# A change to a kernel

A Trainium2 kernel in raw Bass. Each change is traced through the code before it is run; then its result is given, and at the end why.

## The inputs

From the reference program:

~~~python
D_MODEL = 1024
BATCH = 1
SEQ = 256
DEPTH = 2
N_MIXERS = 2
N_GLA_LAYERS = (DEPTH + 1) // 2
N_ATTN_LAYERS = DEPTH // 2
GRID_W = 64
GLA_HEADS = 4
GLA_KEY_DIM = D_MODEL // 2
GLA_VAL_DIM = D_MODEL
GLA_DK = GLA_KEY_DIM // GLA_HEADS
GLA_DV = GLA_VAL_DIM // GLA_HEADS
GLA_GATE_RANK = 16
GLA_GATE_NORMALIZER = 16.0
GLA_CHUNK = 64
GLA_IN_DIM = 2 * GLA_KEY_DIM + 2 * GLA_VAL_DIM + 2 * GLA_GATE_RANK
ATTN_HEAD_DIM = 128
ATTN_Q_HEADS = D_MODEL // ATTN_HEAD_DIM
ATTN_KV_HEADS = 2
ATTN_GROUP = ATTN_Q_HEADS // ATTN_KV_HEADS
ATTN_QKV_DIM = (ATTN_Q_HEADS + 2 * ATTN_KV_HEADS) * ATTN_HEAD_DIM
QUERY_BLOCK = 128
ROPE_THETA = 10000.0
ROPE_PAIRS_PER_AXIS = ATTN_HEAD_DIM // 4
D_FF = 2816
CONV_WIDTH = 3
NORM_EPS = 1e-6
N_A = (DEPTH + 1) // 2
N_B = DEPTH // 2
WIDTH = 3 * D_MODEL // 2
LRU_HEADS = 12
LRU_BLOCK = WIDTH // LRU_HEADS
CONV_A = 4
CONV_B = 3
LRU_C = 8.0
_drawn_inputs = setup_inputs
def setup_inputs(seed=0):
    out = dict(first_inputs(seed))
    for name, value in second_inputs(seed + 1).items():
        if name != "x":
            out[name + "_2"] = value
    return out
def setup_inputs(seed=0):
    import zlib
    import numpy as np
    out = dict(_drawn_inputs(seed))
    spreads = {}
    factors = {'norm_mix': 3.498,
     'norm_ffn': 4.679,
     'gla_norm': 7.648,
     'attn_q_norm': 8.0,
     'attn_k_norm': 8.0,
     'ffn_b_conv': 4.774,
     'norm_g_2': 3.184,
     'a_conv_b_2': 9.587,
     'a_gate_b_2': 33.029,
     'final_g_2': 8.026}
    for name, (base, spread) in spreads.items():
        noise = np.random.default_rng([zlib.crc32(name.encode()), seed]).standard_normal(out[name].shape)
        drawn = base * np.exp(spread * noise) if base else spread * noise
        out[name] = __import__('jax').numpy.asarray(drawn.astype(out[name].dtype))
    for name, factor in factors.items():
        out[name] = (out[name] * factor).astype(out[name].dtype)
    return out
~~~

## The kernel

This version passes the check below. Parts that the changes do not touch are left out, as marked.

~~~python
import math
from contextlib import ExitStack
import numpy as np
import concourse.bass as bass
from concourse import mybir
P = 128
D = 1024
S = 256
T = S // P
KC = D // P
EPS = 1e-6
GLA_HEADS, GLA_DK, GLA_DV, GLA_RANK, CHUNK = 4, 128, 256, 16, 64
GLA_KEYS = GLA_HEADS * GLA_DK
# ... lines 14 to 24 left out
LRU_ITERS = LRU_HEADS // 2
# ... lines 26 to 32 left out
U_LRU = U_FFN[1] + FFN_UNITS
U_SC = U_LRU + 3 * LRU_ITERS
UNITS = U_SC + 3 * SC_ITERS
def sc_half(u):
    n = u - U_SC
# ... lines 38 to 42 left out
C_LCONV = C_GB + 2 * GLA_HEADS
# ... lines 44 to 49 left out
def generations():
    g, f, first, full = 0, 0, {}, {}
    stages = [("rank", 1, 1), ("q", 2, 0), ("k", 2, 0), ("z", 0, 4),
              ("att", 2 * GLA_HEADS, 2 * GLA_HEADS), ("o", 0, 2 * T), ("ffn0", 0, 0),
# ... lines 54 to 56 left out
        first[name], full[name] = g, f + 1
# ... lines 58 to 60 left out
def lru_plan():
# ... lines 62 to 67 left out
    assert u == U_SC
# ... lines 69 to 75 left out
def sc_unit(e, k):
    return up_unit(U_SC, e, k) - (e == SC_ITERS - 1)
# ... lines 78 to 96 left out
RANKS = COPIES * 2 * GLA_RANK
STEP_FFN = [0, FFN_ITERS]
STEP_LRU = 2 * FFN_ITERS
STEP_SC = STEP_LRU + LRU_ITERS + 1
SUM_FFN = [0, 2 * FFN_ITERS - 1]
SUM_SC = 2 * (2 * FFN_ITERS - 1)
RMS = {"mix0": 0, "gla": 2, "k": 4, "q": 5}
ROOTS = ["ffn0", "mix1", "ffn1", "lru", "sc", "final"]
SUMS = {"mix0": 0, "gla": 4, "ffn0": 6, "mix1": 10, "ffn1": 14, "lru": 18, "sc": 22, "final": 26}
class Chain:
    def __init__(self, eng, sem):
        self.eng, self.sem, self.n, self.per, self.i = eng, sem, 0, 0, 0
    def mark(self, ins):
        ins.then_inc(self.sem, 1)
        self.n += 1
    def wait(self):
        self.eng.wait_ge(self.sem, self.n + self.per * self.i)
    def enter(self, per, i):
        self.per, self.i, self.start = per, i, self.n
    def leave(self, trips):
        assert self.n - self.start == self.per, (self.n - self.start, self.per)
        self.n, self.per, self.i = self.start + self.per * trips, 0, 0
def two_block_kernel(nc, x_in, stream, par_in, row_in, wr_in, gup_in, gatew_in, rope_in, out):
    f32, f32r, u32 = mybir.dt.float32, mybir.dt.float32r, mybir.dt.uint32
    ALU, ACT, AX = mybir.AluOpType, mybir.ActivationFunctionType, mybir.AxisListType
    ctx = ExitStack()
    with ctx:
        def sem(name):
            return ctx.enter_context(nc.semaphore(name))
        top = (nc.sbuf_base + 63) // 64 * 64
        def put(name, shape, dt=f32, at=None):
            nonlocal top
            offset = top if at is None else at
            if at is None:
                top += (4 * int(np.prod(shape[1:])) + 63) // 64 * 64
            return nc.alloc_sbuf_tensor_at(name, shape, dt, offset=offset)
        raw = put("raw", [P, RAW, UNIT])
        w_hi = put("w_hi", [P, RING, UNIT], f32r)
        w_lo = put("w_lo", [P, RING, UNIT], f32r)
        x = put("x", [P, T, D])
        hh = put("hh", [P, KC, 2, S], f32r)
        h_hi, h_lo = hh[:, :, 0, :], hh[:, :, 1, :]
        par = put("par", [P, N_PAR])
        row = put("row", [P, N_ROW])
        wr = put("wr", [P, KC, 2 * GLA_RANK])
        gup = put("gup", [RANKS, 2, GLA_KEYS], f32r)
        rope = put("rope", [P, T, 2, HD])
        ident = put("ident", [P, P])
        causal = put("causal", [P, T, P])
        chunk_on = put("chunk_on", [P, S])
        power = put("power", [P, 20])
        rt = put("rt", [RANKS, S], f32r)
        half_mean = put("half_mean", [P, T])
        root = put("root", [P, (T + 1) * len(ROOTS)])
        stat, mean, rstd = (put(n, [P, 20]) for n in ("stat", "mean", "rstd"))
        sp4, sp8, lam_e, lam_s, lam_q, lam_p = (put(n, [P, LRU_HEADS]) for n in ("sp4", "sp8", "lam_e", "lam_s", "lam_q", "lam_p"))
        xn_at = top
        xn = put("xn", [P, T, D])
        a_hi = put("a_hi", [P, 2, 2, S], f32r)
        a_lo = put("a_lo", [P, 2, 2, S], f32r)
        stage_at = top
        gatew_at = nc.sbuf_usable_end // 64 * 64 - 4 * LRU_HEADS * 2 * P
        gatew = put("gatew", [P, LRU_HEADS, 2 * P], at=gatew_at)
        def stage(at, end, *buffers):
            made = []
            for name, shape in buffers:
                made.append(put(name, shape, at=at))
                at += (4 * int(np.prod(shape[1:])) + 31) // 32 * 32
            assert at <= end, (buffers[0][0], at - end)
            return made
        sbuf_end = nc.sbuf_usable_end
        v, qT, kT, la = stage(stage_at, sbuf_end, ("v", [P, T, D]), ("qT", [P, GLA_HEADS, S]),
                              ("kT", [P, GLA_HEADS, S]), ("la", [P, 2, GLA_HEADS, S]))
        wr_hi = put("wr_hi", [P, KC, RANKS], f32r, at=stage_at)
        wr_lo = put("wr_lo", [P, KC, RANKS], f32r, at=stage_at + 4 * KC * RANKS)
        gup_raw = put("gup_raw", [RANKS, 2, GLA_KEYS], at=stage_at + 4 * (T * D + 2 * GLA_HEADS * S))
        lt, = stage(xn_at, stage_at, ("lt", [P, 2, GLA_HEADS, S]))
        ep, en, ed, dd, qd, ki, kd, qt, kt = stage(
            xn_at, stage_at, *((n, [P, 2, S]) for n in ("ep", "en", "ed", "dd", "qd", "ki", "kd")),
            ("qt", [P, 2, P]), ("kt", [P, 2, P]))
        sg = put("sg", [P, T, D], at=xn_at + 4 * T * D)
        cacc, sgl, actf, usum = stage(stage_at, gatew_at, ("cacc", [P, 2, 2, S]), ("sgl", [P, 2, S]), ("actf", [P, 2, S]),
                                      ("usum", [P, 2, 2, S]))
        qT2, qr, kv, kr, kT2, nb, sm, mx, early = stage(
            stage_at, sbuf_end, ("qT2", [P, Q_HEADS, S]), ("qr", [P, T, D]), ("kv", [P, T, 2 * KV_HEADS * HD]),
            ("kr", [P, T, KV_HEADS * HD]), ("kT2", [P, KV_HEADS, S]),
            ("nb", [P, 2, 2]), ("sm", [P, 2, 2]), ("mx", [P, 2, 2]), ("early", [P, 1]))
        tabs, rtmp = stage(xn_at + 8 * D, stage_at, ("tabs", [P, 2, 2, T, HD]), ("rtmp", [P, D]))
        sq = put("sq", [P, D], at=xn_at)
        pt = put("pt", [P, 2, 2, S], at=xn_at)
        kn = put("kn", [P, T, KV_HEADS * HD], at=xn_at + 4 * D + 2 * D)
        pm = put("pm", [P, 2, 2, S], at=xn_at + 4 * D)
        xc, gg, rg, ig, ug, iu = stage(stage_at, gatew_at, *((n, [P, 2, S]) for n in ("xc", "gg", "rg", "ig", "ug", "iu")))
        xb, sgate, su, aa = stage(xn_at, xn_at + 4 * T * D, *((n, [P, 2, S]) for n in ("xb", "sgate", "su", "aa")))
        yy, actl = ig, iu
        pp, ct, sgs, ys, acts = stage(stage_at, gatew_at, *((n, [P, S]) for n in ("pp", "ct", "sgs", "ys", "acts")))
        ring = ctx.enter_context(nc.psum_tensor("ring", [P, 4, 512], f32))
        acc = ctx.enter_context(nc.psum_tensor("acc", [P, T, D], f32))
        x_loaded = [sem(f"x_loaded{t}") for t in range(T)]
        consts_loaded, gatew_loaded = sem("consts_loaded"), sem("gatew_loaded")
        rows_loaded = sem("rows_loaded")
        bank_done = sem("bank_done")
        half_added = sem("half_added")
        gup_loaded, gup_hi_ready, gup_ready = (sem(n) for n in ("gup_loaded", "gup_hi_ready", "gup_ready"))
        wr_hi_ready, wr_lo_ready = sem("wr_hi_ready"), sem("wr_lo_ready")
        raw_loaded = [sem(f"raw_loaded{s}") for s in range(RAW)]
        hi_split = sem("hi_split")
        lo_split = sem("lo_split")
        used = sem("used")
        filled = sem("filled")
        ring_free = sem("ring_free")
        acc_free = [sem(f"acc_free{t}") for t in range(T)]
        sumsq = sem("sumsq")
        head_sumsq = sem("head_sumsq")
        rms_ready = sem("rms_ready")
        half_ready, root_ready, inverse_ready = sem("half_ready"), sem("root_ready"), sem("inverse_ready")
        final_inverse, weighted = sem("final_inverse"), sem("weighted")
        xn_ready = sem("xn_ready")
        xn_front = sem("xn_front")
        x_turned = sem("x_turned")
        h_front = sem("h_front")
        h_hi_ready = sem("h_hi_ready")
        h_lo_ready = sem("h_lo_ready")
        heads_hi_ready = sem("heads_hi_ready")
        made = sem("made")
        tables_ready = sem("tables_ready")
        z_read = sem("z_read")
        z_abs, soft_ready, scan_ready = sem("z_abs"), sem("soft_ready"), sem("scan_ready")
        dd_ready, exps_ready, prod_ready = sem("dd_ready"), sem("exps_ready"), sem("prod_ready")
        v_ready, sg_ready = sem("v_ready"), sem("sg_ready")
        taps_ready = sem("taps_ready")
        gate_ready = sem("gate_ready")
        act_ready = sem("act_ready")
        a_hi_ready, a_lo_ready = sem("a_hi_ready"), sem("a_lo_ready")
        q_tile = sem("q_tile")
        q_read = sem("q_read")
        sq_ready, roped = sem("sq_ready"), sem("roped")
        k_turned, kT_taken, q_turned, qT_taken = (sem(n) for n in ("k_turned", "kT_taken", "q_turned", "qT_taken"))
        qT_front = sem("qT_front")
        nb_ready, exp_ready = sem("nb_ready"), sem("exp_ready")
        scores_ready = sem("scores_ready")
        probs_ready = sem("probs_ready")
        probs_turned = sem("probs_turned")
        pt_ready = sem("pt_ready")
        o_ready, o_free = sem("o_ready"), sem("o_free")
        lam_ready, sp4_ready = sem("lam_ready"), sem("sp4_ready")
        ri_ready, tanh_ready, decay_ready, sqrt_ready = (sem(n) for n in ("ri_ready", "tanh_ready", "decay_ready", "sqrt_ready"))
        cross_ready, summed = sem("cross_ready"), sem("summed")
        ffn_conv = sem("ffn_conv")
        pp_ready = sem("pp_ready")
        branch_free = sem("branch_free")
        conv_ready = sem("conv_ready")
        gate_free = sem("gate_free")
        branch_crossed, gate_crossed, gate_summed = sem("branch_crossed"), sem("gate_crossed"), sem("gate_summed")
        branch_used = sem("branch_used")
        out_ready, out_stored = [sem(f"out_ready{n}") for n in range(2 * T)], sem("out_stored")
        act_own, dve_own, pool_own = sem("act_own"), sem("dve_own"), sem("pool_own")
# ... lines 254 to 273 left out
        def _(sp):
# ... lines 275 to 304 left out
            loads(first, U_SC + 2)
            with sp.Fori(0, SC_ITERS - 3) as i:
                for k in range(RAW):
                    sp.wait_ge(lo_split, RAW * i + U_SC + 2 + k - RAW + 1)
                    load(U_SC + 2 + k, i, half=k == 2)
            for u in range(U_SC + 2 + RAW * (SC_ITERS - 3), UNITS):
                sp.wait_ge(lo_split, u - RAW + 1)
                load(u, half=sc_half(u))
            for t, half in ((0, 1), (0, 0), (1, 1), (1, 0)):
                at = slice(half * 512, (half + 1) * 512)
# ... lines 315 to 318 left out
        def _(pool):
# ... lines 320 to 326 left out
            own.mark(nc.gpsimd.memset(chunk_on[:, :], 1.0))
# ... lines 328 to 330 left out
            nc.gpsimd.affine_select(out=chunk_on[:, :].rearrange("p (c n) -> p c n", n=CHUNK),
                                    in_=chunk_on[:, :].rearrange("p (c n) -> p c n", n=CHUNK),
                                    compare_op=ALU.is_gt, fill=0.0, base=0,
                                    pattern=[[0, S // CHUNK], [1, CHUNK]], channel_multiplier=0).then_inc(made, 1)
            def rms(first, n, width, by=1.0):
                own.mark(nc.gpsimd.tensor_scalar(mean[:, first:first + n], stat[:, first:first + n],
                                                 by / width, by * EPS, ALU.mult, ALU.add))
# ... lines 338 to 340 left out
            def rms_of_x(name):
                for t in range(T):
                    pool.wait_ge(sumsq, SUMS[name] + 2 * t + 1)
                    part = nc.gpsimd.tensor_scalar(half_mean[:, t:t + 1], stat[:, 2 * t:2 * t + 1], EPS, None, ALU.add)
# ... lines 345 to 350 left out
                    own.mark(nc.gpsimd.tensor_tensor(mean[:, t:t + 1], stat[:, 2 * t + 1:2 * t + 2], half_mean[:, t:t + 1], ALU.add))
# ... lines 352 to 356 left out
            for t in range(T):
                pool.wait_ge(sumsq, SUMS["gla"] + t + 1)
                rms(GLA_HEADS * t, GLA_HEADS, GLA_DV)
# ... lines 360 to 383 left out
        def _(act):
            own = Chain(act, act_own)
            def split(u, i=0, half=False):
                n = UNIT // 2 if half else UNIT
                act.wait_ge(raw_loaded[u % RAW], 16 * (u // RAW + 1) + 16 * (RING // RAW) * i)
                if u >= RING:
                    act.wait_ge(used, u - RING + 1 + RING * i)
                nc.scalar.activation(w_hi[:, u % RING, 0:n], raw[:, u % RAW, 0:n], ACT.Copy).then_inc(hi_split, 1)
# ... lines 392 to 394 left out
            def sums(t, name, halves=(0, 1)):
                for half in halves:
                    if name != "mix0":
                        act.wait_ge(*((half_added, T * LAYERS.index(name) + t + 1), (acc_free[t], FREED[name]))[half])
                    at = slice(half * 512, (half + 1) * 512)
# ... lines 400 to 460 left out
            for d in range(2):
                for b in range(2):
                    act.wait_ge(filled, FULL["z"] + 2 * d + b)
                    for k in range(2):
                        h = 2 * b + k
                        c = C_GB + GLA_HEADS * d + h
                        last = nc.scalar.activation(lt[:, d, h, :], z_of(d, h), ACT.Abs, bias=par[:, c:c + 1])
# ... lines 468 to 471 left out
            for d in range(2):
                own.mark(nc.scalar.activation(lt[:, d, :, :], lt[:, d, :, :], ACT.Exp, scale=-1.0))
            own.wait()
            for d in range(2):
                nc.scalar.activation(lt[:, d, :, :], lt[:, d, :, :], ACT.Ln, bias=1.0).then_inc(soft_ready, 1)
            for u in range(5, 9):
                split(u)
            def exps(h):
# ... lines 480 to 482 left out
                nc.scalar.activation(ep[:, :, :], la[:, :, h, :], ACT.Exp, scale=1.0 / GATE_NORM).then_inc(exps_ready, 1)
                nc.scalar.activation(en[:, :, :], la[:, :, h, :], ACT.Exp, scale=-1.0 / GATE_NORM).then_inc(exps_ready, 1)
                nc.scalar.activation(ed[:, :, :], dd[:, :, :], ACT.Exp, scale=1.0 / GATE_NORM).then_inc(exps_ready, 1)
# ... lines 486 to 490 left out
            for h in range(1, GLA_HEADS):
# ... lines 492 to 498 left out
            for t in range(T):
                if t == 1:
                    split(16)
                for h in range(GLA_HEADS):
                    if h % 2 == 0:
                        act.wait_ge(filled, FULL["o"] + 2 * t + h // 2)
                    c = GLA_HEADS * t + h
                    last = nc.scalar.activation(xn[:, t, h * GLA_DV:(h + 1) * GLA_DV], o_of(t, h), ACT.Square, accum_out=stat[:, c:c + 1])
                    own.mark(last) if h < GLA_HEADS - 1 else last.then_inc(sumsq, 1)
# ... lines 508 to 565 left out
            def squares(t, half):
# ... lines 567 to 575 left out
                at = slice(half * 512, (half + 1) * 512)
# ... lines 577 to 675 left out
                own.wait()
                if e == 0:
                    act.wait_ge(sp4_ready, 1)
                for k in range(2):
                    h = 2 * e + k
                    nc.scalar.activation(ug[:, k, :], rg[:, k, :], ACT.Tanh, scale=sp4[:, h:h + 1]).then_inc(tanh_ready, 1)
            def lru_taps(j):
                if j:
                    act.wait_ge(branch_used, j)
                act.wait_ge(branch_free, j + 1)
                for k in range(2):
                    c = C_LCONV + 5 * (2 * j + k)
                    last = nc.scalar.activation(xc[:, k, :], xb[:, k, :], ACT.Identity,
                                                scale=par[:, c + 3:c + 4], bias=par[:, c + 4:c + 5])
                last.then_inc(taps_ready, 1)
            def decays(e):
                for k in range(2):
                    h = 2 * e + k
                    nc.scalar.activation(aa[:, k, :], rg[:, k, :], ACT.Exp, scale=sp8[:, h:h + 1]).then_inc(decay_ready, 1)
            def roots(e, parts=(slice(0, 2),)):
                act.wait_ge(tanh_ready, 2 * e + 2)
                for k in parts:
                    nc.scalar.activation(su[:, k, :], ug[:, k, :], ACT.Sqrt).then_inc(sqrt_ready, 1)
            def gated(j):
                act.wait_ge(used, LRU_UNIT["g", j] + 1)
                if j == 0:
                    nc.scalar.activation(gg[:, :, :], ring[:, 2:4, S:2 * S], ACT.Copy).then_inc(gate_crossed, 1)
                    act.wait_ge(gate_summed, 1)
                    gate = gg[:, :, :]
                else:
                    act.wait_ge(gate_free, j)
                    gate = ring[:, GATE_BANK, :].rearrange("p (k s) -> p k s", k=2)
                nc.scalar.activation(sgate[:, :, :], gate, ACT.Sigmoid).then_inc(gate_ready, 1)
            def act_high(e):
                act.wait_ge(act_ready, STEP_LRU + e + 1)
                act.wait_ge(used, LRU_UNIT["d", e - 2] + 1 if e >= 2 else U_LRU)
                nc.scalar.activation(a_hi[:, e % 2, :, :], actl[:, :, :], ACT.Copy).then_inc(a_hi_ready, 1)
            for j in range(LRU_ITERS):
                e, plan = j - 1, LRU_AHEAD[j]
                branch_taken(j)
                if j:
                    gates(e)
                    tanhs(e)
                lru_taps(j)
                if j:
                    decays(e)
                    roots(e)
                if j < 2:
                    gated(j)
                for u in plan[0]:
                    split(u)
                if j >= 2:
                    gated(j)
                for u in plan[1]:
                    split(u)
                if j == LRU_ITERS - 1:
                    last_gates(j)
                elif j:
                    act_high(e)
                for u in plan[2]:
                    split(u)
            e = LRU_ITERS - 1
            tanhs(e)
            decays(e)
            roots(e, (0, 1))
            for plan in LRU_AHEAD[LRU_ITERS]:
                for u in plan:
                    split(u)
            for k in range(2):
                act.wait_ge(act_ready, STEP_LRU + e + k + 1)
                if k == 0:
                    act.wait_ge(used, LRU_UNIT["d", e - 2] + 1)
                nc.scalar.activation(a_hi[:, e % 2, k, :], actl[:, k, :], ACT.Copy).then_inc(a_hi_ready, 1)
# ... lines 749 to 758 stand in the diff
                nc.scalar.activation(ct[:, :], pp[:, :], ACT.Identity, scale=par[:, bass.ds(c + 2, 1)], bias=0.0).then_inc(taps_ready, 1)
                if first:
                    split(U_SC + 5 + 3 * e, i, half=sc_half(U_SC + 5 + 3 * e))
                if splits:
                    crossed(sc_unit(e, 1) + 1 + 6 * i, 1)
                    act.wait_ge(summed, SUM_SC + 2 * e + 2 + 4 * i)
                    gate = usum[:, 1, 1, :]
                else:
                    act.wait_ge(used, sc_unit(e, 1) + 1)
                    gate = ring[:, 2, S:2 * S]
                nc.scalar.activation(sgs[:, :], gate, ACT.Silu).then_inc(gate_ready, 1)
                act.wait_ge(act_ready, STEP_SC + e + 1 + 2 * i)
                if splits:
                    act.wait_ge(used, U_SC + 3 * e - 1 + 6 * i)
                nc.scalar.activation(a_hi[:, e % 2, 0 if splits else 1, :], acts[:, :], ACT.Copy).then_inc(a_hi_ready, 1)
                for k in range(1, splits):
                    split(U_SC + 5 + 3 * e + k, i, half=sc_half(U_SC + 5 + 3 * e + k))
            sc_step(0, first=True)
            with act.Fori(0, (SC_ITERS - 6) // 2) as i:
                for e in (1, 2):
                    sc_step(e, i)
            for e in range(SC_ITERS - 5, SC_ITERS - 2):
                sc_step(e)
            sc_step(SC_ITERS - 2, splits=1)
            sc_step(SC_ITERS - 1, splits=0)
            root_table("final")
            def scaled(t, half):
                at = slice(half * 512, (half + 1) * 512)
                act.wait_ge(final_inverse, t + 1)
                act.wait_ge(weighted, T * t + 1)
                nc.scalar.activation(xn[:, t, at], xn[:, t, at], ACT.Copy, scale=rstd[:, t:t + 1]).then_inc(out_ready[2 * t + half], 1)
            sums(0, "final")
            rooted("final", 0)
            sums(1, "final", (0,))
            scaled(0, 0)
            sums(1, "final", (1,))
            rooted("final", 1)
            scaled(1, 0)
        @block.vector
        def _(dve):
            own = Chain(dve, dve_own)
            def split(u, i=0, half=False):
                n = UNIT // 2 if half else UNIT
                dve.wait_ge(hi_split, u + 1 + RING * i)
                nc.vector.tensor_tensor(w_lo[:, u % RING, 0:n], raw[:, u % RAW, 0:n], w_hi[:, u % RING, 0:n].bitcast(f32),
                                        ALU.subtract).then_inc(lo_split, 1)
            def split_half(u, half):
                at = slice(half * UNIT // 2, (half + 1) * UNIT // 2)
                dve.wait_ge(hi_split, u + 1)
                last = nc.vector.tensor_tensor(w_lo[:, u % RING, at], raw[:, u % RAW, at], w_hi[:, u % RING, at].bitcast(f32), ALU.subtract)
                own.mark(last) if half == 0 else last.then_inc(lo_split, 1)
            def inverted(name, t):
                n = T * ROOTS.index(name) + t
                dve.wait_ge(root_ready, n + 1)
                last = nc.vector.reciprocal(rstd[:, t:t + 1], root[:, n:n + 1])
                if (name, t) == ("sc", 0):
                    last.then_inc(inverse_ready, 1)
                    dve.wait_ge(inverse_ready, 1)
                elif name == "final":
                    last.then_inc(final_inverse, 1)
                    dve.wait_ge(final_inverse, t + 1)
                else:
                    own.mark(last)
                    own.wait()
            def normed(name, t, half):
                if name in ROOTS:
                    if half == 0:
                        inverted(name, t)
                else:
                    dve.wait_ge(rms_ready, RMS[name] + t + 1)
                at = slice(half * 512, (half + 1) * 512)
                nc.vector.tensor_scalar(xn[:, t, at], x[:, t, at], rstd[:, t:t + 1], None, ALU.mult).then_inc(xn_ready, 1)
            def front(name, t=0, b=0):
# ... lines 832 to 849 left out
            def low_of(name, t, b):
# ... lines 851 to 854 left out
                for kc in range(4 * b, 4 * b + 4):
                    c = C_GAMMA[name] + kc
                    part = slice(t * P, (t + 1) * P)
# ... lines 858 to 861 left out
            def residual(layer, units, t, halves=(0, 1)):
                for half in halves:
# ... lines 864 to 867 left out
                    at = slice(half * 512, (half + 1) * 512)
                    nc.vector.tensor_tensor(x[:, t, at], acc[:, t, at], x[:, t, at], ALU.add).then_inc(
# ... lines 870 to 898 left out
            def summing(units, k):
                dve.wait_ge(cross_ready, units)
                nc.vector.tensor_tensor(usum[:, k, :, :], ring[:, 2 * k:2 * k + 2, 0:S], usum[:, k, :, :],
                                        ALU.add).then_inc(summed, 1)
            def two(bank):
                return ring[:, bank % 4, :].rearrange("p (k s) -> p k s", k=2)
            for t in range(T):
                dve.wait_ge(x_loaded[t], 16)
                for half in range(2):
                    normed("mix0", t, half)
                if t == 0:
                    dve.wait_ge(consts_loaded, 16 * N_CONSTS)
                    front("mix0", 0)
            for b in range(2):
                front("mix0", 1, b)
            low("mix0")
            dve.wait_ge(wr_hi_ready, 1)
            nc.vector.tensor_tensor(copies(wr_lo), wr[:, :, :].unsqueeze(2).to_broadcast([P, KC, COPIES, 2 * GLA_RANK]),
                                    copies(wr_hi).bitcast(f32), ALU.subtract).then_inc(wr_lo_ready, 1)
            split(0)
            split(1)
            dve.wait_ge(filled, FULL["rank"])
            lower = slice(2 * GLA_RANK, 4 * GLA_RANK)
            own.mark(nc.vector.tensor_copy(rt[:, :], ring[0:RANKS, GEN["rank"] % 4, 0:S]))
            own.wait()
            nc.vector.tensor_tensor(rt[lower, :], ring[lower, GEN["rank"] % 4, 0:S], rt[lower, :].bitcast(f32),
                                    ALU.subtract).then_inc(ring_free, 1)
            dve.wait_ge(gup_hi_ready, 1)
            lower = slice(4 * GLA_RANK, RANKS)
            nc.vector.tensor_tensor(gup[lower, :, :], gup_raw[lower, :, :], gup[lower, :, :].bitcast(f32),
                                    ALU.subtract).then_inc(gup_ready, 1)
            def evicted(n):
                if n < 2:
                    dve.wait_ge(used, U_Q + n + 1)
                    nc.vector.tensor_scalar(qT[:, 2 * n:2 * n + 2, :], two(GEN["q"] + n), GLA_DK ** -0.5, None,
                                            ALU.mult).then_inc(ring_free, 1)
                else:
                    dve.wait_ge(used, U_Q + n + 1)
                    nc.vector.tensor_copy(kT[:, 2 * n - 4:2 * n - 2, :], two(GEN["q"] + n)).then_inc(ring_free, 1)
            split(2)
            evicted(0)
            split(3)
            evicted(1)
            for d in range(2):
                for b in range(2):
                    dve.wait_ge(z_abs, 2 * d + b + 1)
                    for k in range(2):
                        h = 2 * b + k
                        c = C_GB + GLA_HEADS * d + h
                        last = nc.vector.tensor_scalar(la[:, d, h, :], z_of(d, h), par[:, c:c + 1], 0.0, ALU.add, ALU.min)
                        own.mark(last) if k == 0 else last.then_inc(z_read, 1)
            evicted(2)
            split(4)
            dve.wait_ge(lam_ready, 1)
            own.mark(nc.vector.tensor_scalar(lam_q[:, :], lam_e[:, :], 2.0, None, ALU.add))
            own.wait()
            own.mark(nc.vector.reciprocal(lam_p[:, :], lam_q[:, :]))
            own.wait()
            own.mark(nc.vector.tensor_tensor(lam_s[:, :], lam_e[:, :], lam_p[:, :], ALU.mult))
            own.wait()
            own.mark(nc.vector.tensor_tensor(lam_q[:, :], lam_s[:, :], lam_s[:, :], ALU.mult))
            own.mark(nc.vector.memset(lam_p[:, :], 1.0 / 17))
            for n in (15, 13, 11, 9, 7, 5, 3, 1):
                own.wait()
                own.mark(nc.vector.tensor_tensor(lam_p[:, :], lam_p[:, :], lam_q[:, :], ALU.mult))
                own.wait()
                own.mark(nc.vector.tensor_scalar(lam_p[:, :], lam_p[:, :], 1.0 / n, None, ALU.add))
            own.wait()
            own.mark(nc.vector.tensor_tensor(lam_p[:, :], lam_p[:, :], lam_s[:, :], ALU.mult))
            own.mark(nc.vector.tensor_scalar(lam_q[:, :], par[:, C_LAM:C_LAM + LRU_HEADS], -1.0, 0.0, ALU.mult, ALU.max))
            own.wait()
            own.mark(nc.vector.scalar_tensor_tensor(out=lam_p[:, :], in0=lam_p[:, :], scalar=2.0, in1=lam_q[:, :],
                                                    op0=ALU.mult, op1=ALU.add))
            own.wait()
            own.mark(nc.vector.tensor_scalar(sp8[:, :], lam_p[:, :], -LRU_C, None, ALU.mult))
            nc.vector.tensor_scalar(sp4[:, :], lam_p[:, :], LRU_C / 2, None, ALU.mult).then_inc(sp4_ready, 1)
            split(5)
# ... lines 976 to 994 stand in the diff
                    end = by_chunk[:, :, CHUNK - 1:CHUNK] if d == 0 else by_chunk[:, :, 0:1]
                    last = nc.vector.tensor_tensor(dd[:, d, :].rearrange("p (c n) -> p c n", n=CHUNK),
                                                   end.to_broadcast([P, S // CHUNK, CHUNK]), by_chunk, ALU.subtract)
                    own.mark(last) if d == 0 else last.then_inc(dd_ready, 1)
            def products(h):
                dve.wait_ge(exps_ready, 3 * h + 3)
                for o, e, s in ((qd, ep, qT), (ki, en, kT), (kd, ed, kT)):
                    own.mark(nc.vector.tensor_tensor(o[:, :, :], e[:, :, :], s[:, h:h + 1, :].to_broadcast([P, 2, S]), ALU.mult))
                own.wait()
                C = CHUNK
                own.mark(nc.vector.tensor_scalar(kt[:, 0, 0:C], kd[:, 0, 0:C], ep[:, 0, 2 * C - 1:2 * C], None, ALU.mult))
                own.mark(nc.vector.tensor_copy(kt[:, 0, C:2 * C], kd[:, 0, C:2 * C]))
                own.mark(nc.vector.tensor_copy(qt[:, 0, 0:C], qd[:, 0, 2 * C:3 * C]))
                own.mark(nc.vector.tensor_scalar(qt[:, 0, C:2 * C], qd[:, 0, 3 * C:4 * C], ep[:, 0, 3 * C - 1:3 * C], None, ALU.mult))
                own.mark(nc.vector.tensor_copy(kt[:, 1, 0:C], kd[:, 1, 2 * C:3 * C]))
                own.mark(nc.vector.tensor_scalar(kt[:, 1, C:2 * C], kd[:, 1, 3 * C:4 * C], ep[:, 1, 2 * C:2 * C + 1], None, ALU.mult))
                own.mark(nc.vector.tensor_scalar(qt[:, 1, 0:C], qd[:, 1, 0:C], ep[:, 1, C:C + 1], None, ALU.mult))
                nc.vector.tensor_copy(qt[:, 1, C:2 * C], qd[:, 1, C:2 * C]).then_inc(prod_ready, 1)
            def scores(h):
                g = GEN["att"] + 2 * h
                near, far = (b[:, h, :].rearrange("p (t c) -> p t c", t=T) for b in (qT, kT))
                dve.wait_ge(filled, FULL["att"] + 2 * h)
                own.mark(nc.vector.tensor_copy(near, ring[:, g % 4, T * P:2 * T * P].rearrange("p (t c) -> p t c", t=T)))
                own.wait()
                nc.vector.copy_predicated(near, causal[:, :, :].bitcast(u32),
# ... lines 1020 to 1029 stand in the diff
                products(h)
                if h + 1 < GLA_HEADS:
                    differences(h + 1)
                split(9 + h)
            split(13)
            scores(GLA_HEADS - 1)
            for u in range(14, 16):
                split(u)
            for t in range(T):
                dve.wait_ge(rms_ready, RMS["gla"] + t + 1)
                for h in range(GLA_HEADS):
                    at = slice(h * GLA_DV, (h + 1) * GLA_DV)
                    c = GLA_HEADS * t + h
                    last = nc.vector.scalar_tensor_tensor(out=xn[:, t, at], in0=o_of(t, h), scalar=rstd[:, c:c + 1],
                                                          in1=sg[:, t, at], op0=ALU.mult, op1=ALU.mult)
                    if h % 2 == 1:
                        last.then_inc(xn_ready, 1)
                if t == 0:
                    front("turn")
                    low_of("turn", 0, 0)
            low_of("turn", 0, 1)
            split(16)
            for b in range(2):
                low_of("turn", 1, b)
            split(17)
            residual(1, U_GO + 4, 0)
            for half in range(2):
                normed("ffn0", 0, half)
            split(18)
            front("ffn0")
            for b in range(2):
                low_of("ffn0", 0, b)
            residual(1, U_GO + 4, 1)
            for half in range(2):
                normed("ffn0", 1, half)
            for b in range(2):
                low_of("ffn0", 1, b)
            split(19)
            def ffn(n):
                B, C, J, M = U_FFN[n], C_FFN[n], STEP_FFN[n], SUM_FFN[n]
                def conv(e, i, k, alone=False):
                    dve.wait_ge(taps_ready, 2 * J + 2 * e + k + 1 + 4 * i)
                    for tap, out_at, in_at in ((0, slice(1, S), slice(0, S - 1)), (2, slice(0, S - 1), slice(1, S))):
                        for half in range(2):
                            c = C + 8 * (2 * e + k) + 4 * half + tap + 32 * i
                            lo = half * S
                            at = ring[:, 2, lo + in_at.start:lo + in_at.stop] if alone else usum[:, k, half, in_at]
                            last = nc.vector.scalar_tensor_tensor(
                                out=cacc[:, k, half, out_at], in0=at,
                                scalar=par[:, bass.ds(c, 1)], in1=cacc[:, k, half, out_at], op0=ALU.mult, op1=ALU.add)
                            if (tap, half) != (2, 1):
                                own.mark(last)
                        if tap == 0:
                            own.wait()
                    last.then_inc(ffn_conv, 1)
                def step(e, i=0, first=False, last=False):
                    summing(M + 2 * e + 1 + 4 * i, 0)
                    if not first and not last:
                        split(B + 4 + 3 * e, i)
                    conv(e, i, 0)
                    if first:
                        split(B + 4 + 3 * e, i)
                        summing(M + 2 * e + 2 + 4 * i, 1)
                        conv(e, i, 1)
                        split(B + 5 + 3 * e, i)
                    elif last:
                        conv(e, i, 1, alone=True)
                    else:
                        summing(M + 2 * e + 2 + 4 * i, 1)
                        split(B + 5 + 3 * e, i)
                        conv(e, i, 1)
                        split(B + 6 + 3 * e, i)
                    dve.wait_ge(gate_ready, J + e + 1 + 2 * i)
                    own.wait()
# ... lines 1104 to 1130 left out
            def rotate(o, a, tmp, heads, n, t, freed=None):
# ... lines 1132 to 1145 left out
                return nc.vector.tensor_tensor(o, o, tmp, ALU.add)
# ... lines 1147 to 1151 left out
            nc.vector.tensor_reduce(out=stat[:, 16:16 + NK], in_=sq[:, 0:NK * HD].rearrange("p (g n) -> p g n", g=NK),
                                    axis=AX.X, op=ALU.add).then_inc(head_sumsq, 1)
# ... lines 1154 to 1175 left out
            def q_sums(t):
                dve.wait_ge(sq_ready, 2 * t + 3)
                nc.vector.tensor_reduce(out=stat[:, t * Q_HEADS:(t + 1) * Q_HEADS],
                                        in_=squared(t)[:, :].rearrange("p (g n) -> p g n", g=Q_HEADS), axis=AX.X,
                                        op=ALU.add).then_inc(head_sumsq, 1)
# ... lines 1181 to 1201 left out
            def heads_low(n):
                t, j = n // PAIRS, n % PAIRS
                part = slice(t * P, (t + 1) * P)
# ... lines 1205 to 1266 left out
            def lru_conv(j):
                if j == 0:
                    dve.wait_ge(branch_crossed, 1)
                    nc.vector.tensor_tensor(xb[:, :, :], ring[:, 0:2, 0:S], xb[:, :, :], ALU.add).then_inc(branch_free, 1)
                    dve.wait_ge(branch_free, 1)
                dve.wait_ge(taps_ready, 2 * STEP_LRU + j + 1)
                for back in (1, 2, 3):
                    for k in range(2):
                        c = C_LCONV + 5 * (2 * j + k) + 3 - back
                        last = nc.vector.scalar_tensor_tensor(
                            out=xc[:, k, back:S], in0=xb[:, k, 0:S - back], scalar=par[:, c:c + 1],
                            in1=xc[:, k, back:S], op0=ALU.mult, op1=ALU.add)
# ... lines 1279 to 1283 left out
            def scanned(e, k):
                own.mark(nc.vector.tensor_tensor_scan(out=yy[:, k, :], data0=aa[:, k, :], data1=iu[:, k, :], initial=0.0,
                                                      op0=ALU.mult, op1=ALU.add))
            def decayed(e):
                dve.wait_ge(branch_used, e + 1)
                dve.wait_ge(decay_ready, 2 * e + 2)
                own.mark(nc.vector.scalar_tensor_tensor(out=iu[:, :, :], in0=aa[:, :, :], scalar=1.0, in1=iu[:, :, :],
                                                        op0=ALU.add, op1=ALU.mult))
# ... lines 1292 to 1302 left out
            def lru_gate(j):
                if j == 0:
                    dve.wait_ge(gate_crossed, 1)
                    nc.vector.tensor_tensor(gg[:, :, :], ring[:, 2:4, 0:S], gg[:, :, :], ALU.add).then_inc(gate_summed, 1)
# ... lines 1307 to 1356 left out
            split_half(U_SC + 1, 0)
            late_boundary(5, U_SC, "sc")
            split_half(U_SC + 1, 1)
            for u in range(U_SC + 2, U_SC + 4):
                split(u)
            def sc_step(e, i=0, splits=3):
# ... lines 1363 to 1366 left out
                if splits:
                    split(U_SC + 4 + 3 * e, i, half=sc_half(U_SC + 4 + 3 * e))
                dve.wait_ge(taps_ready, 2 * STEP_LRU + LRU_ITERS + e + 1 + 2 * i)
                own.mark(nc.vector.scalar_tensor_tensor(out=ct[:, 1:S], in0=pp[:, 0:S - 1], scalar=par[:, bass.ds(c + 1, 1)],
                                                        in1=ct[:, 1:S], op0=ALU.mult, op1=ALU.add))
                own.wait()
                own.mark(nc.vector.scalar_tensor_tensor(out=ct[:, 2:S], in0=pp[:, 0:S - 2], scalar=par[:, bass.ds(c, 1)],
                                                        in1=ct[:, 2:S], op0=ALU.mult, op1=ALU.add))
# ... lines 1375 to 1386 left out
                if splits:
                    split(U_SC + 5 + 3 * e, i, half=sc_half(U_SC + 5 + 3 * e))
# ... lines 1389 to 1392 left out
                if splits == 3:
                    split(U_SC + 6 + 3 * e, i, half=sc_half(U_SC + 6 + 3 * e))
# ... lines 1395 to 1404 left out
            def weigh(t, half):
                at = slice(half * 512, (half + 1) * 512)
# ... lines 1407 to 1409 left out
            last_half = slice(512, D)
# ... lines 1411 to 1425 left out
        def _(pe):
# ... lines 1427 to 1608 left out
            for d in range(2):
                for h in range(GLA_HEADS):
# ... lines 1611 to 1618 left out
            def scores(h):
# ... lines 1620 to 1623 left out
                for t in range(T):
                    lo = t * P
                    nc.tensor.matmul(ring[:, g % 4, lo:lo + P], ki[:, 0, lo:lo + P], qd[:, 0, lo:lo + P],
                                     start=True, stop=True, skip_group_check=True)
                    nc.tensor.matmul(ring[0:C, g % 4, lo + C:lo + P], kd[:, 0, lo:lo + C], qd[:, 0, lo + C:lo + P],
                                     start=True, stop=True, skip_group_check=True)
                    up = T * P + lo
                    nc.tensor.matmul(ring[:, g % 4, up:up + P], ki[:, 1, lo:lo + P], qd[:, 1, lo:lo + P],
                                     start=True, stop=True, skip_group_check=True)
                    last = nc.tensor.matmul(ring[C:P, g % 4, up:up + C], kd[:, 1, lo + C:lo + P], qd[:, 1, lo:lo + C],
# ... lines 1634 to 1636 left out
                for d in range(2):
                    last = nc.tensor.matmul(ring[:, (g + 1) % 4, d * P:(d + 1) * P], kt[:, d, :], qt[:, d, :],
                                            start=True, stop=True, skip_group_check=True)
                last.then_inc(filled, 1)
            for h in range(GLA_HEADS):
# ... lines 1642 to 1644 left out
                tall(U_G + h, of_h, (2 * h, 2 * h + 1), first=h == 0, end=h == GLA_HEADS - 1)
            for t in range(T):
                for h in range(GLA_HEADS):
                    if (t, h) == (0, 0):
                        pe.wait_ge(ring_free, GEN["att"] + 2 * GLA_HEADS)
                    at = slice(h * GLA_DV, (h + 1) * GLA_DV)
# ... lines 1651 to 1700 left out
            for t in range(T):
                g = GEN["kv"] + t
                bank(g)
                for rank, parts in enumerate((((0, 0), (0, 1)), ((1, 0),))):
                    if (t, rank) == (0, 1):
                        turn("mix1", 1)
                    for kc in range(KC):
                        (has_high, has_low_of)[rank]("mix1", t, kc)
                        at = slice(kc % 4 * 512, (kc % 4 + 1) * 512)
# ... lines 1710 to 1896 left out
            first_pair("sc", U_SC, turn_at=(0, 4))
            sc_up(1)
            sc_down(0, U_SC + 4)
            with pe.Fori(0, (SC_ITERS - 4) // 2) as i:
                for e in (2, 3):
                    sc_up(e, i)
                    sc_down(e - 1, U_SC + 3 * e + 1, i)
# ... lines 1904 to 1922 left out
def weight_stream(w):
# ... lines 1924 to 1926 left out
    for first in (0, GLA_KEYS):
        for n in range(2):
            units.append(wide_unit(gla, list(range(first + 256 * n, first + 256 * (n + 1)))))
    for first in (2 * GLA_KEYS, 2 * GLA_KEYS + D):
# ... lines 1931 to 1952 left out
    units += [lru[u] for u in range(U_LRU, U_SC)]
# ... lines 1954 to 1962 left out
def channel_parameters(w):
    cols = [tiles(w["norm_mix"][0]), np.tile(tiles(w["gla_norm"][0]), (1, GLA_HEADS)), tiles(w["norm_ffn"][0]), tiles(w["norm_mix"][1]), tiles(w["norm_ffn"][1]),
# ... lines 1965 to 2012 left out
~~~

## The check

Each version is built for the chip and then run in the instruction-level simulator with its race detector on. The run must end, and the outputs must be finite and agree with the reference within bounds. A version can fail by a data race, a semaphore race, a deadlock, NaN or inf, wrong values, a read of memory that it has not written, or a refusal by the build. The simulator fills memory that was never written with NaN and refuses most reads of bytes that still belong to an earlier tile.

## Change 1, to the kernel above

~~~diff
--- before.py
+++ after.py
@@ -749,10 +749,11 @@
             late_boundary("sc")
             for u in range(U_SC + 2, U_SC + 4):
                 split(u)
-            split(U_SC + 4, half=True)
             def sc_step(e, i=0, splits=3, first=False):
                 c = C_SCONV + 3 * e + 6 * i
                 crossed(sc_unit(e, 0) + 1 + 6 * i, 0)
+                if first:
+                    split(U_SC + 4, half=True)
                 if splits and not first:
                     split(U_SC + 5 + 3 * e, i, half=sc_half(U_SC + 5 + 3 * e))
                 act.wait_ge(pp_ready, e + 1 + 2 * i)
@@ -976,19 +977,15 @@
             evicted(3)
             split(6)
             dve.wait_ge(made, 3)
-            for d in range(2):
+            def scanned_gates(d, h):
+                order = slice(None) if d == 0 else slice(S - 1, None, -1)
+                own.mark(nc.vector.tensor_tensor_scan(out=la[:, d, h, order], data0=chunk_on[:, :], data1=lt[:, d, h, order],
+                                                      initial=0.0, op0=ALU.mult, op1=ALU.add))
+            def log_gates(d):
                 dve.wait_ge(soft_ready, d + 1)
                 own.wait()
                 dve.wait_ge(z_read, 4)
                 own.mark(nc.vector.tensor_tensor(lt[:, d, :, :], la[:, d, :, :], lt[:, d, :, :], ALU.subtract))
-                if d == 1:
-                    split(7)
-                own.wait()
-                for h in range(GLA_HEADS):
-                    order = slice(None) if d == 0 else slice(S - 1, None, -1)
-                    own.mark(nc.vector.tensor_tensor_scan(out=la[:, d, h, order], data0=chunk_on[:, :], data1=lt[:, d, h, order],
-                                                          initial=0.0, op0=ALU.mult, op1=ALU.add))
-            own.wait()
             def differences(h):
                 for d in range(2):
                     by_chunk = la[:, d, h, :].rearrange("p (c n) -> p c n", n=CHUNK)
@@ -1020,10 +1017,21 @@
                                           ring[:, g % 4, 0:T * P].rearrange("p (t c) -> p t c", t=T)).then_inc(ring_free, 1)
                 dve.wait_ge(filled, FULL["att"] + 2 * h + 1)
                 nc.vector.tensor_copy(far, ring[:, (g + 1) % 4, 0:T * P].rearrange("p (t c) -> p t c", t=T)).then_inc(ring_free, 1)
+            log_gates(0)
+            own.wait()
+            for h in range(GLA_HEADS):
+                scanned_gates(0, h)
+            log_gates(1)
+            split(7)
+            own.wait()
+            scanned_gates(1, 0)
+            own.wait()
             differences(0)
-            split(8)
+            for h in range(1, GLA_HEADS):
+                scanned_gates(1, h)
             products(0)
             differences(1)
+            split(8)
             split(9)
             for h in range(1, GLA_HEADS):
                 scores(h - 1)
~~~

### Trace

1. The diff, in order.
 - Hunk 1, ScalarE: `split(U_SC + 4, half=True)` moves from before `sc_step` into it, after `crossed(...)`, when `first` is set. It touches `w_hi`, `raw`, `hi_split`, `raw_loaded`, `used`.
 - Hunk 2, VectorE: the loop over `d` becomes `scanned_gates(d, h)` and `log_gates(d)`, with the final `own.wait()` removed. It touches `lt`, `la`, `chunk_on`, `soft_ready`, `z_read`, `dve_own`.
 - Hunk 3, VectorE: calls to these are placed after `scores` is defined. `differences(0)` now comes after the scan of (1, 0) only. Scans (1, 1) to (1, 3) follow it, and `split(8)` moves behind `differences(1)`.

2. Hunk 1. Does the later split change the order of `hi_split`? The preceding increments are for U_SC+2 and U_SC+3. Next comes U_SC+4 inside `sc_step(0, first=True)`, then U_SC+5 after the `taps_ready` activation. The count order is unchanged, and the VectorE `hi_split` waits still name the same units.

3. Can hunk 1 deadlock? `crossed(sc_unit(0, 0) + 1, 0)` now precedes the split. It concerns the first up unit, and PE consumes U_SC+4 only in `sc_down(0, U_SC + 4)`, after `first_pair` and `sc_up(1)`. PE needs nothing from U_SC+4 to finish that up unit. The body of `crossed` is left out, but its argument is a unit count below U_SC+4. No cycle appears in the printed lines.

4. Hunk 2, the first trips. `log_gates(0)` waits `soft_ready` 1, the own chain and `z_read` 4, then writes `lt[:, 0]`. The call site has `own.wait()` before the four scans of d = 0, so their read of `lt[:, 0]` is ordered. `log_gates(1)` waits `soft_ready` 2 and the own chain, then writes `lt[:, 1]`. After `split(7)` comes `own.wait()`, then scan (1, 0). The next `own.wait()` makes `la[:, 0, 0]` and `la[:, 1, 0]` complete before `differences(0)` reads them. As far as `la` goes, this is sound.

5. Do the deferred scans supply `la` for later heads in time? `products(0)` holds an `own.wait()` after its three products, and scans (1, 1) to (1, 3) are marked before it. `differences(1)` follows `products(0)`, so `la[:, 1, 1]` is complete by then. That read closes on `products`' own `own.wait()`.

6. Does the delayed `split(8)` starve anything? ScalarE runs `split(5)` to `split(8)` before `exps`. Going by the printed load form, `lo_split >= u - RAW + 1`, with `for k in range(RAW)` and `half=k == 2` suggesting RAW of 3, the load of unit 8 needs count 6, which `split(5)` gives. `products(0)` waits for `exps_ready` 3, whose producers need `dd_ready` from `differences(0)`. None of this visibly needs `split(8)`. The lines between `exps(0)` and the head loop are left out; no cycle is seen.

7. What memory do the deferred scans read? They read `lt[:, 1, h, order]`. The placement is `lt, = stage(xn_at, stage_at, ("lt", [P, 2, GLA_HEADS, S]))`, so `lt` occupies 2·4·256·4 = 8192 bytes from `xn_at`:
 - `lt[:, 1, 0]` is bytes 4096 to 5120;
 - `lt[:, 1, 1]` is 5120 to 6144;
 - `lt[:, 1, 2]` is 6144 to 7168;
 - `lt[:, 1, 3]` is 7168 to 8192.

8. What else lives there? `ep, en, ed, dd, ...` are staged from the same `xn_at`, each from `ep` to `kd` `[P, 2, S]`, 2048 bytes with no padding under the 32-byte rounding:
 - `ep` is 0 to 2048 and `en` 2048 to 4096;
 - `ed` is 4096 to 6144;
 - `dd` is 6144 to 8192;
 - `qd` starts at 8192, beyond `lt`.
 So `dd[:, 0]` is exactly `lt[:, 1, 2]`, `dd[:, 1]` is exactly `lt[:, 1, 3]`, and `ed[:, 1]` is `lt[:, 1, 1]`.

9. In the old code, all eight scans and the removed `own.wait()` preceded `differences(0)`, so `lt` was dead before `dd` was written. Now `differences(0)` writes `dd[:, 0]` and `dd[:, 1]` first. The first is marked on `own`, the second does `then_inc(dd_ready, 1)`, and no wait follows before the scans. Scan (1, 2) then reads the bytes of `dd[:, 0]` and scan (1, 3) those of `dd[:, 1]`. Does the VectorE queue make that safe? The Trainium skill's Vector engine page says that its drain does not make a same-engine read after write safe. Neither a wait nor an explicit drain stands here, so these are unordered pairs. Had they been ordered, the scans would still read chunk differences in place of log gates.

10. Does another engine collide too? ScalarE's `exps(0)` writes `ed` from `dd`, the result signalled by `dd_ready`. The wait line in `exps` is left out, but the activation of `ed` consumes `dd`, and the `dd_ready` signal of `differences(0)` is raised by an instruction that precedes scan (1, 1). That scan reads `lt[:, 1, 1]`, which is `ed[:, 1]`. VectorE's next signal toward ScalarE after the scans comes only behind `products(0)`, which itself waits for `exps_ready` 3. Nothing can make `ed` wait for scan (1, 1): a cross-engine write against read, also unordered.

11. Operands are unchanged in kind, and no tensor is added, so no build refusal is indicated. The faults rank as follows. The missing order between `dd` writes and scans (1, 2) and (1, 3), and between `ed` and scan (1, 1), exists on every schedule and is what a race detector should report. Wrong `la` for heads 2 and 3 would follow from the same overlap. The forecast is a data race in SBUF at the `lt` bytes shared with `dd` and `ed`.

Verdict before the run: it fails with a data race (chance of passing: 3 in 100).

### Result

The version failed with a data race.

~~~text
RaceCondition: Single-core race (core 0)
READ(lt_86) without proper synchronization with prior op WRITE(dd_90) which is DVE instruction #73, but this READ is only synchronized with DVE instructions through #72.
Prior Instruction I-1929 : DVE TensorTensor wait:S[dve_own]>=37 out=[dt.float32@dd_90_set:[[512, 128], [1, 256]]] in=[dt.float32@la_82_set+63:[[2048, 128], [64, 4], [0, 64]], dt.float32@la_82_set:[[2048, 128], [1, 256]]] op=AluOpType.subtract  update:S[dve_own]++1
Current Instruction I-1932 : DVE TensorScalarPtr out=[dt.float32@la_82_set+1791:[[2048, 128], [-1, 256]]] in=[dt.float32@chunk_on_61_set:[[256, 128], [1, 256]], 0, dt.float32@lt_86_set+1791:[[2048, 128], [-1, 256]]] op0=AluOpType.mult reverse0=False op1=AluOpType.add reverse1=False apply_transpose=False is_tensor_scalar_addr=False is_scalar_tensor_tensor=True is_tensor_tensor_scan=True negate_second_output=False  update:S[dve_own]++1
~~~

## Trying a fix

Step 9 found it: I-1932, reading `lt_86` from offset 1791 down, is scan (1, 2); I-1929, DVE #73, writes `dd[:, 0]`. Steps 8 and 10 add `dd[:, 1]` and `ed[:, 1]`. Early differences need bytes apart from `lt`; swapping the stage order supplies them.

~~~diff
--- before.py
+++ after.py
@@ -172,7 +172,8 @@
         gup_raw = put("gup_raw", [RANKS, 2, GLA_KEYS], at=stage_at + 4 * (T * D + 2 * GLA_HEADS * S))
         lt, = stage(xn_at, stage_at, ("lt", [P, 2, GLA_HEADS, S]))
-        ep, en, ed, dd, qd, ki, kd, qt, kt = stage(
-            xn_at, stage_at, *((n, [P, 2, S]) for n in ("ep", "en", "ed", "dd", "qd", "ki", "kd")),
-            ("qt", [P, 2, P]), ("kt", [P, 2, P]))
+        qd, ki, kd, qt, kt, ep, en, ed, dd = stage(
+            xn_at, stage_at, *((n, [P, 2, S]) for n in ("qd", "ki", "kd")),
+            ("qt", [P, 2, P]), ("kt", [P, 2, P]),
+            *((n, [P, 2, S]) for n in ("ep", "en", "ed", "dd")))
         sg = put("sg", [P, T, D], at=xn_at + 4 * T * D)
         cacc, sgl, actf, usum = stage(stage_at, gatew_at, ("cacc", [P, 2, 2, S]), ("sgl", [P, 2, S]), ("actf", [P, 2, S]),
@@ -1030,4 +1031,5 @@
             for h in range(1, GLA_HEADS):
                 scanned_gates(1, h)
+            own.wait()
             products(0)
             differences(1)
~~~

`lt` now shares its 8192 bytes only with `qd`, `ki`, `kd`, `qt` and `kt`, first written by `products(0)`; the added `own.wait()` puts the deferred scans before those writes. `ep`, `en`, `ed` and `dd` take bytes 8192 to 16384, and the total stays 16384. The risk is reuse by `sg` and `xn`, or an earlier user of the `a_hi` bytes in left-out lines; the order of the heads makes both unlikely. Chance of passing: 84 in 100.

The patched version passed the check.

The run confirms that the patch cures the fault (the patched version was not run on a chip): the early `differences(0)` stays. Not shown is whether the added `own.wait()` was needed beside the new layout; it bears only on `kd`, whose bytes 4096 to 6144 cover the `lt[:, 1, 1]` that scan (1, 1) reads, since `products` waits again before it writes `qt` and `kt`. The word "only" in the text on the patch holds among the buffers of this stage: `xn` and the later `sq`, `pt`, `pm`, `kn`, `xb`, `sgate`, `su` and `aa` are placed on the bytes of `lt` too. That the left-out users of these bytes leave them alone shows only as a passing run. Hunk 1 was not tested alone.

## Why change 1 failed

The rule that decides the case, that VectorE's own drain does not make a same-engine read after write safe, comes from the Trainium skill's Vector engine page; here neither a wait nor an explicit drain stands between the two. The same page reports that one Vector instruction in between removed the stale read, and two stand between I-1929 and I-1932, so the harm on a chip does not rest on a stale read. Before the change all eight scans and an `own.wait()` stood ahead of `differences(0)`, so `lt` was dead when its bytes were reused. A chip would be harmed (not run): the code's own order stores chunk differences over log gates before the scans read them, so a wait alone would not have helped.

The trace in hindsight. The forecast before the run was right; steps 8 and 9 decided it. Step 3 rested on the left-out body of `crossed`, and step 6 on an inferred `RAW` of 3 and on left-out lines. The failing run settles neither, but the patched version passed with hunk 1 and the delayed `split(8)` in place. Step 10's pair, the `ed` write against scan (1, 1), is not in the message; the patched version has no such pair, since `ed` begins there at byte 12288, past the end of `lt`. Step 11's wrong values for heads 2 and 3 leave out head 1, whose log gates step 10's pair puts at risk as well.

To carry over. When reads are moved later past writes to other buffers, add up the byte ranges of all buffers placed by address, whatever their base: the moved read may now follow the overwriting of its own bytes.
